# Start-up and first projection of the trunk: loading of the small vectors, input DMA queues, when the x blocks are scaled and the gate weights split, and ordering edges on the Scalar and Vector queues

A Trainium2 kernel in Tile, reviewed for correctness before it was run.

## The reference

~~~python
import jax, jax.numpy as jnp
from jax import lax
import numpy as np
D_MODEL = 1024
BATCH = 1
SEQ = 1024
DEPTH = 1
N_MIXERS = 2
D_FF = 4 * D_MODEL
EPS = 1e-6
GLA_HEADS = 4
GLA_DK = D_MODEL // 2
GLA_DV = D_MODEL
GLA_HEAD_K = GLA_DK // GLA_HEADS
GLA_HEAD_V = GLA_DV // GLA_HEADS
GLA_GATE_RANK = 16
GLA_GATE_NORM = 16.0
GLA_CHUNK = 64
GLA_IN = 2 * GLA_DK + 2 * GLA_DV + GLA_GATE_RANK
FOX_HEADS = 16
FOX_HEAD_DIM = D_MODEL // FOX_HEADS
FOX_BLOCK = 128
FOX_IN = 3 * D_MODEL + FOX_HEADS + D_MODEL
kernel_name = "gla_fox_interleaved_hybrid"
def rms_norm(x, g):
    xf = x.astype(jnp.float32)
    y = xf * lax.rsqrt(jnp.mean(xf * xf, axis=-1, keepdims=True) + EPS)
    return (y * g.astype(jnp.float32)).astype(x.dtype)
def sqrelu_mlp(h, w1, w2):
    return jnp.square(jax.nn.relu(h @ w1)) @ w2
def gla_mixer(h, w_in, w_gk_up, b_gk, g_onorm, w_out):
    B, S, _ = h.shape
    C = GLA_CHUNK
    N = S // C
    proj = h @ w_in
    q, k, v, r, gk_low = jnp.split(
        proj, [GLA_DK, 2 * GLA_DK, 2 * GLA_DK + GLA_DV, 2 * GLA_DK + 2 * GLA_DV], axis=-1)
    log_a = jax.nn.log_sigmoid((gk_low @ w_gk_up + b_gk).astype(jnp.float32)) / GLA_GATE_NORM
    def to_chunks(t, dh):
        return t.astype(jnp.float32).reshape(B, N, C, GLA_HEADS, dh).transpose(1, 0, 3, 2, 4)
    qc = to_chunks(q, GLA_HEAD_K) * (GLA_HEAD_K ** -0.5)
    kc = to_chunks(k, GLA_HEAD_K)
    vc = to_chunks(v, GLA_HEAD_V)
    gc = to_chunks(log_a, GLA_HEAD_K)
    causal = jnp.tril(jnp.ones((C, C), dtype=bool))
    def step(state, inp):
        qb, kb, vb, gb = inp
        b = jnp.cumsum(gb, axis=-2)
        o_inter = jnp.einsum('bhck,bhkv->bhcv', qb * jnp.exp(b), state)
        diff = b[:, :, :, None, :] - b[:, :, None, :, :]
        decay = jnp.exp(jnp.where(causal[:, :, None], diff, -jnp.inf))
        attn = jnp.einsum('bhik,bhjk,bhijk->bhij', qb, kb, decay)
        o_intra = jnp.einsum('bhij,bhjv->bhiv', attn, vb)
        b_last = b[:, :, -1:, :]
        k_dec = kb * jnp.exp(b_last - b)
        state = state * jnp.exp(b_last[:, :, 0, :])[..., None] + jnp.einsum('bhck,bhcv->bhkv', k_dec, vb)
        return state, o_inter + o_intra
    state0 = jnp.zeros((B, GLA_HEADS, GLA_HEAD_K, GLA_HEAD_V), jnp.float32)
    _, o = lax.scan(step, state0, (qc, kc, vc, gc))
    o = o.transpose(1, 0, 3, 2, 4).reshape(B, S, GLA_HEADS, GLA_HEAD_V).astype(h.dtype)
    o = rms_norm(o, g_onorm).reshape(B, S, GLA_DV)
    return (o * jax.nn.silu(r)) @ w_out
def fox_mixer(h, w_in, b_f, g_q, g_k, w_out):
    B, S, _ = h.shape
    H, Dh = FOX_HEADS, FOX_HEAD_DIM
    nb = S // FOX_BLOCK
    proj = h @ w_in
    q, k, v, f_logit, o_gate = jnp.split(
        proj, [D_MODEL, 2 * D_MODEL, 3 * D_MODEL, 3 * D_MODEL + H], axis=-1)
    q = rms_norm(q.reshape(B, S, H, Dh), g_q).transpose(0, 2, 1, 3)
    k = rms_norm(k.reshape(B, S, H, Dh), g_k).transpose(0, 2, 1, 3)
    v = v.reshape(B, S, H, Dh).transpose(0, 2, 1, 3)
    log_f = jax.nn.log_sigmoid((f_logit + b_f).astype(jnp.float32))
    c = jnp.cumsum(log_f, axis=1).transpose(0, 2, 1)
    scale = Dh ** -0.5
    key_pos = jnp.arange(S)
    q_blocks = q.reshape(B, H, nb, FOX_BLOCK, Dh).transpose(2, 0, 1, 3, 4)
    c_blocks = c.reshape(B, H, nb, FOX_BLOCK).transpose(2, 0, 1, 3)
    def attend(args):
        qb, cq, blk = args
        s = jnp.einsum('bhqd,bhkd->bhqk', qb, k).astype(jnp.float32) * scale
        s = s + cq[..., None] - c[:, :, None, :]
        q_pos = blk * FOX_BLOCK + jnp.arange(FOX_BLOCK)
        s = jnp.where(key_pos[None, :] <= q_pos[:, None], s, -jnp.inf)
        p = jax.nn.softmax(s, axis=-1)
        return jnp.einsum('bhqk,bhkd->bhqd', p.astype(v.dtype), v)
    o = lax.map(attend, (q_blocks, c_blocks, jnp.arange(nb)))
    o = o.transpose(1, 0, 3, 2, 4).reshape(B, S, D_MODEL)
    return (o * jax.nn.sigmoid(o_gate)) @ w_out
def setup_inputs(seed: int = 0) -> dict:
    key = jax.random.key(seed)
    ks = jax.random.split(key, 24)
    f32 = jnp.float32
    nrm = lambda k, shape, fan_in: jax.random.normal(k, shape, f32) * (fan_in ** -0.5)
    gain = lambda k, n: 1.0 + 0.05 * jax.random.normal(k, (n,), f32)
    return {
        "x": jax.random.normal(ks[0], (BATCH, SEQ, D_MODEL), f32),
        "l0_norm_mix": gain(ks[1], D_MODEL),
        "l0_w_in": nrm(ks[2], (D_MODEL, GLA_IN), D_MODEL),
        "l0_w_gk_up": nrm(ks[3], (GLA_GATE_RANK, GLA_DK), GLA_GATE_RANK),
        "l0_b_gk": 0.1 * jax.random.normal(ks[4], (GLA_DK,), f32),
        "l0_g_onorm": gain(ks[5], GLA_HEAD_V),
        "l0_w_out": nrm(ks[6], (GLA_DV, D_MODEL), GLA_DV),
        "l0_norm_ffn": gain(ks[7], D_MODEL),
        "l0_w_ff1": nrm(ks[8], (D_MODEL, D_FF), D_MODEL),
        "l0_w_ff2": nrm(ks[9], (D_FF, D_MODEL), D_FF),
        "l1_norm_mix": gain(ks[10], D_MODEL),
        "l1_w_in": nrm(ks[11], (D_MODEL, FOX_IN), D_MODEL),
        "l1_b_f": jax.random.uniform(ks[12], (FOX_HEADS,), f32, 1.0, 5.0),
        "l1_g_q": gain(ks[13], FOX_HEAD_DIM),
        "l1_g_k": gain(ks[14], FOX_HEAD_DIM),
        "l1_w_out": nrm(ks[15], (D_MODEL, D_MODEL), D_MODEL),
        "l1_norm_ffn": gain(ks[16], D_MODEL),
        "l1_w_ff1": nrm(ks[17], (D_MODEL, D_FF), D_MODEL),
        "l1_w_ff2": nrm(ks[18], (D_FF, D_MODEL), D_FF),
        "final_norm": gain(ks[19], D_MODEL),
    }
def reference(x, l0_norm_mix, l0_w_in, l0_w_gk_up, l0_b_gk, l0_g_onorm, l0_w_out,
              l0_norm_ffn, l0_w_ff1, l0_w_ff2,
              l1_norm_mix, l1_w_in, l1_b_f, l1_g_q, l1_g_k, l1_w_out,
              l1_norm_ffn, l1_w_ff1, l1_w_ff2, final_norm):
    layers = (
        (l0_norm_mix, (l0_w_in, l0_w_gk_up, l0_b_gk, l0_g_onorm, l0_w_out), l0_norm_ffn, l0_w_ff1, l0_w_ff2),
        (l1_norm_mix, (l1_w_in, l1_b_f, l1_g_q, l1_g_k, l1_w_out), l1_norm_ffn, l1_w_ff1, l1_w_ff2),
    )
    mixers = (gla_mixer, fox_mixer)
    for i in range(DEPTH):
        norm_mix, mix_params, norm_ffn, w1, w2 = layers[i]
        x = x + mixers[i % N_MIXERS](rms_norm(x, norm_mix), *mix_params)
        x = x + sqrelu_mlp(rms_norm(x, norm_ffn), w1, w2)
    return rms_norm(x, final_norm)
_drawn_inputs = setup_inputs
def setup_inputs(seed=0):
    import zlib
    import numpy as np
    out = dict(_drawn_inputs(seed))
    spreads = {}
    factors = {}
    for name, (base, spread) in spreads.items():
        noise = np.random.default_rng([zlib.crc32(name.encode()), seed]).standard_normal(out[name].shape)
        drawn = base * np.exp(spread * noise) if base else spread * noise
        out[name] = __import__('jax').numpy.asarray(drawn.astype(out[name].dtype))
    for name, factor in factors.items():
        out[name] = (out[name] * factor).astype(out[name].dtype)
    return out
~~~

## The kernel before

This version passed the check below.

Parts that the change does not touch are left out, as marked.

~~~python
from contextlib import ExitStack
import concourse.bass as bass
import concourse.tile as tile
from concourse import mybir
from concourse._compat import with_exitstack
from concourse.masks import make_identity
F32 = mybir.dt.float32
F32R = mybir.dt.float32r
BF16 = mybir.dt.bfloat16
U16 = mybir.dt.uint16
I32 = mybir.dt.int32
AF = mybir.ActivationFunctionType
ALU = mybir.AluOpType
P = 128
T = 1024
D = 1024
KT = D // P
TT = T // P
H = 4
DV = 256
FF = 4096
NF = FF // P
NC = FF // 1024
EPS = 1e-6
GN = 1.0 / 16.0
QS = 128.0 ** -0.5
MID = 63
LEVELS = (64, 32, 16, 8, 4, 2, 1)
RANGE = 960.0
def order_after(tc, inst, other, wait=True):
    kind = mybir.DependencyClass.Sync if wait else mybir.DependencyClass.NoSync
    tc.add_manual_dep(inst.ins, other.ins.name, mybir.DependencyInfo(kind, mybir.DependencyReason.DATA),
                      reason="order of phases")
@with_exitstack
def hybrid_trunk(ctx: ExitStack, tc: tile.TileContext, x, xT, w_head, w_r, w_gk, w_up,
                 w_out, w_ff1, w_ff2, vecs, g_fin, out):
    nc = tc.nc
    act, dve, pe, pool = nc.scalar, nc.vector, nc.tensor, nc.gpsimd
    sb = ctx.enter_context(tc.tile_pool(name="sb", bufs=1))
    dram = ctx.enter_context(tc.tile_pool(name="dram", bufs=1, space=bass.MemoryType.DRAM))
    ps = ctx.enter_context(tc.tile_pool(name="ps", bufs=1, space=bass.MemoryType.PSUM))
    BUFS = dict(big=8, hq=4, vx=8, raw=2, wa=6, wb=4, g4=6, at=1, wup=1, st=8, mm=3, gl=5)
    SHAPE = dict(big=[P, 2048], hq=[P, 2048], at=[P, 512], wup=[P, 512], st=[P, 16], mm=[P, 512], gl=[P, 512])
    count = [0]
    def new(tag, dtype=F32):
        count[0] += 1
        pool_ = ps if tag in ("mm", "gl") else sb
        return pool_.tile(SHAPE.get(tag, [P, 1024]), dtype, tag=tag, bufs=BUFS[tag], name=f"{tag}{count[0]}")
    def f32(ap):
        return ap.bitcast(F32)
    def mm(o, w, m, start, stop, partial=False):
        pe.matmul(o, w, m, start=start, stop=stop, skip_group_check=partial)
    def mm3(o, whi, wlo, mhi, mlo, start, stop, partial=False):
        mm(o, whi, mhi, start, False, partial)
        mm(o, whi, mlo, False, False, partial)
        mm(o, wlo, mhi, False, stop, partial)
    last = {}
    def split(hi, lo, src):
        last["split"] = act.activation(hi, src, AF.Copy)
        dve.tensor_tensor(lo, src, f32(hi), op=ALU.subtract)
    vec = sb.tile([P, 30], F32, name="vec")
    act.preload_act_table_set("natural_log_exp_and_others")
    ones = sb.tile([P, P], F32, name="ones")
    dve.memset(ones, 1.0)
    g_mix, b_gk, g_on, g_ffn = vec[:, 0:8], vec[:, 8:12], vec[:, 12:14], vec[:, 14:22]
    one, eps, nb_gk = vec[:, 22:23], vec[:, 23:24], vec[:, 24:28]
    pool.memset(one, 1.0)
    pool.memset(eps, EPS)
    ident = sb.tile([P, P], F32, name="ident")
    make_identity(nc, ident)
    cmask = sb.tile([P, 1, P], F32, name="cmask")
    pool.memset(cmask, 1.0)
    pool.affine_select(cmask[:, 0, :], cmask[:, 0, :], [[1, P]], ALU.is_ge, 0.0, base=0, channel_multiplier=-1)
    top = sb.tile([P, 8 * H], F32, name="top")
    def rstd_of(y, ss, n, cnt):
        m, t = new("st")[:, 0:n], new("st")[:, 0:n]
        act.activation(y, ss, AF.Ln, scale=1.0 / cnt, bias=eps)
        act.activation(y, y, AF.Exp, scale=-0.5)
        dve.tensor_scalar(m, ss, -0.5 / cnt, -0.5 * EPS, op0=ALU.mult, op1=ALU.add)
        if n == 1:
            dve.scalar_tensor_tensor(t, y, y, m, op0=ALU.mult, op1=ALU.mult)
        else:
            dve.tensor_tensor(t, y, y, op=ALU.mult)
            dve.tensor_tensor(t, t, m, op=ALU.mult)
        dve.scalar_tensor_tensor(y, t, 1.5, y, op0=ALU.add, op1=ALU.mult)
    def bc(ap, shape):
        return ap.to_broadcast(shape)
    def run(general):
        stat = {n: sb.tile([P, w], F32, tag=n, bufs=1, name=f"{n}{int(general)}")
                for n, w in dict(ss1=8, rstd1=8, ss2=8, rstd2=8, rstd3=8, tok=32, est=96).items()}
        ss1, rstd1, ss2, rstd2, rstd3 = (stat[n] for n in ("ss1", "rstd1", "ss2", "rstd2", "rstd3"))
        r_sq, r_qs, r_neg, r_ss = (stat["tok"][:, 8 * n:8 * n + 8] for n in range(4))
        e_in, e_out, e_mid = (stat["est"][:, 32 * n:32 * n + 32].rearrange("p (h c) -> p h c", c=TT) for n in range(3))
        def half(hf):
            return slice(hf * 512, hf * 512 + 512)
        BANK = "UVUVUWU"
        USUAL, PLAIN = (0, 1, 2, 3, 4, 5, 6), (0, 5, 1, 2, 3, 4, 6)
        PART = ("11", "22", "12", "12", "22", "11", "21")
        ADD, SUB = ALU.add, ALU.subtract
        def form(s_form, late):
            if late:
                f = [list(e) for e in form(s_form, False)]
                f[4][1], f[2][1] = f[2][1][1:], f[2][1][:1]
                return f
            if s_form:
                return (("11", ()), ("t", (("t", "21", ADD, "22"),)), ("t", (("t", "t", SUB, "11"), ("21", "11", SUB, "21"))),
                        ("t", (("t", "12", SUB, "t"),)), ("21", ()), ("12", ()), ("22", ()))
            return (("11", ()), ("t", (("t", "12", SUB, "11"),)), ("t", (("t", "22", SUB, "t"), ("12", "22", SUB, "12"))),
                    ("22", ()), ("12", ()), ("21", ()), ("t", (("t", "21", SUB, "t"),)))
        def kl(tile_):
            return tile_.rearrange("p (k l t) -> p k l t", k=2, l=2)
        class Side:
            def __init__(self, s_form, blocks, eng, temp, made=None, late=False):
                self.s_form, self.form, self.blocks, self.eng, self.temp, self.made = (
                    s_form, form(s_form, late), blocks, eng, temp, made)
            def ap(self, name, kp, n):
                if name == "t" and "t" not in self.blocks:
                    self.blocks["t"] = self.temp()
                return self.blocks[name](kp, n)
            def sums(self, n):
                for kp in (0, 2):
                    for o, x_, op, y_ in self.form[n][1]:
                        self.eng.tensor_tensor(*(self.ap(b, kp, 2) for b in (o, x_, y_)), op=op)
            def split(self, n):
                out = []
                for kh in range(2):
                    v = kl(new("big", F32R))
                    split(v[:, :, 0, :], v[:, :, 1, :], self.ap(self.form[n][0], 2 * kh, 2))
                    out.append(v)
                if self.made:
                    self.made(n, out)
                return out
        def in_tile(tile_):
            v = tile_.rearrange("p (k t) -> p k t", t=512)
            return lambda kp, n: v[:, kp:kp + n, :]
        def in_pair(units):
            vs = [u.rearrange("p (k t) -> p k t", t=512) for u in units]
            return lambda kp, n: vs[kp // 2][:, kp % 2:kp % 2 + n, :]
        W_TAGS = {True: {"11": "wa", "21": "wa", "22": "wb", "12": "wb"},
                  False: {"11": "wb", "12": "wa", "22": "wa", "21": "wb"}}
        def weight_side(s_form, src, eng, first_tag=None, late=False):
            side = Side(s_form, {}, eng, lambda: in_pair([new("wa"), new("wa")]), late=late)
            def load(name):
                tag = first_tag if first_tag and name == "11" else W_TAGS[s_form][name]
                units = [new(tag), new(tag)]
                side.blocks[name] = in_pair(units)
                for kh in range(2):
                    src(int(name[0]) - 1, int(name[1]) - 1, kh, units[kh])
            side.load = load
            return side
        def pair_temp():
            return in_pair([new("raw"), new("raw")])
        bank = {}
        def step(n, lhs, rhs, sink, by_lane=False, between={}, fine=False):
            b = BANK[n]
            def product(lane, kp):
                kh, k = kp // 2, kp % 2
                if n in (0, 1, 5) and kp == 0:
                    bank[b, lane] = new("gl" if b == "U" or lane == 0 else "mm")
                ls = slice(lane * P, lane * P + P)
                mm3(bank[b, lane], lhs[kh][:, k, 0, ls], lhs[kh][:, k, 1, ls], rhs[kh][:, k, 0, :], rhs[kh][:, k, 1, :],
                    n in (0, 1, 5) and kp == 0, n in (3, 5, 6) and kp == 3, True)
                if kp == 3:
                    sink(n, lane, bank[b, lane])
            if by_lane:
                for lane in range(4):
                    for kp in range(4):
                        product(lane, kp)
                        for f in between.get((lane, kp), ()):
                            f()
            elif fine:
                for kp in range(4):
                    for lane in range(4):
                        product(lane, kp)
            else:
                for kh in range(2):
                    for lane in range(4):
                        product(lane, 2 * kh)
                        product(lane, 2 * kh + 1)
        def chunks_of(plan, ops, hooks, sinks, last_by_lane=False, turns={}):
            def operand(i, at):
                which, order = plan[i][2], plan[i][4]
                w, x_ = plan[i][which], plan[i][1 - which]
                made = {}
                for turn in turns.get((i, at), ("W", "n", "x", "X") if which == 0 else ("x", "X", "W", "n")):
                    if turn == "x":
                        x_.sums(order[at])
                    elif turn == "X":
                        made[1 - which] = x_.split(order[at])
                    elif turn == "w":
                        w.sums(order[at])
                    elif turn == "W":
                        made[which] = w.split(order[at])
                    elif at < 6:
                        w.sums(order[at + 1])
                return made[0], made[1]
            def load(i, names):
                if i < len(plan):
                    w = plan[i][plan[i][2]]
                    for name in names[w.s_form]:
                        w.load(name)
            if not ops:
                ops.append(operand(0, 0))
            for i, (_, _, _, sink, order) in enumerate(plan):
                for at, n in enumerate(order):
                    for f in hooks.get((i, at), ()):
                        f()
                    cur = ops.pop(0)
                    if at == 5:
                        load(i + 1, {True: ("11", "12"), False: ("11", "12", "22")})
                    if at == 6:
                        load(i + 1, {True: ("21", "22"), False: ("21",)})
                    nxt = (i, at + 1) if at < 6 else (i + 1, 0)
                    if nxt[0] < len(plan):
                        ops.append(operand(*nxt))
                    for f in hooks.get((i, at, "then"), ()):
                        f()
                    here = {k[2:]: v for k, v in hooks.items() if len(k) == 4 and k[:2] == (i, at)}
                    final_step = last_by_lane and (i, at) == (len(plan) - 1, 6)
                    step(n, *cur, sinks.get((i, at), sink), bool(here) or final_step, here, (i, at) in fine_steps)
        fine_steps = set()
        def from_qk(a, b, kh, dst):
            kt = 4 * b + 2 * kh
            d3 = dst.rearrange("p (k f) -> p k f", k=2)
            nc.sync.dma_start(d3[:, :, 0:P], w_head[0, kt // 2].rearrange("p (k n) -> p k n", k=2)[:, :, a * P:a * P + P])
            for k in range(2):
                nc.sync.dma_start(d3[:, k, P:].rearrange("p (h c) -> p h c", c=P),
                                  w_head[1:H, a][:, :, (kt + k) * P:(kt + k + 1) * P].rearrange("h p c -> p h c"))
        def from_v(a, b, kh, dst):
            kt = 4 * b + 2 * kh
            d3 = dst.rearrange("p (k f) -> p k f", k=2)
            for i in range(2):
                h = 2 * a + i
                if h == 0:
                    s3 = w_head[0, kt // 2].rearrange("p (k n) -> p k n", k=2)[:, :, 256:512]
                else:
                    s3 = w_head[h, 2 + b][:, 2 * kh * DV:(2 * kh + 2) * DV].rearrange("p (k n) -> p k n", k=2)
                nc.sync.dma_start(d3[:, :, i * DV:i * DV + DV], s3)
        def x_piece(kt, n, hf):
            return xT[kt * P:(kt + n) * P, half(hf)].rearrange("(k p) t -> p k t", p=P)
        wqk = weight_side(True, from_qk, dve, late=True)
        xv = [[dram.tile([P, 2048], F32, name=f"xv{n}{kh}{int(general)}") for kh in range(2)] for n in range(8)]
        X12 = 7
        def keep(n, tiles):
            for kh in range(2):
                nc.sync.dma_start(xv[n][kh], tiles[kh].rearrange("p k l t -> p (k l t)").bitcast(F32))
        xq = Side(False, {}, dve, pair_temp, made=lambda n, tiles: n not in (0, 5) and keep(n, tiles), late=True)
        def scaled(raw, kt):
            act.activation(raw, raw, AF.Copy, scale=g_mix[:, kt:kt + 1])
        def scaled_split(hi, lo, raw, kt, on_act=True):
            g = g_mix[:, kt:kt + 1]
            if on_act:
                act.activation(hi, raw, AF.Copy, scale=g)
            else:
                dve.tensor_scalar(hi, raw, g, None, op0=ALU.mult)
            dve.scalar_tensor_tensor(lo, raw, g, f32(hi), op0=ALU.mult, op1=ALU.subtract)
        def load_x(name):
            i, j = int(name[0]) - 1, int(name[1]) - 1
            units = [new("vx"), new("vx")]
            xq.blocks[name] = in_pair(units)
            for kh in range(2):
                nc.sync.dma_start(units[kh].rearrange("p (k t) -> p k t", k=2), x_piece(4 * i + 2 * kh, 2, j))
            for kp in range(4):
                scaled(xq.blocks[name](kp, 1)[:, 0, :], 4 * i + kp)
        def first():
            xu, wu = [new("vx"), new("vx")], [new("wa"), new("wa")]
            xq.blocks["11"], wqk.blocks["11"] = in_pair(xu), in_pair(wu)
            xt, wt = ([kl(new("big", F32R)) for _ in range(2)] for _ in range(2))
            with tc.high_priority():
                for kt in range(4):
                    kh, k = kt // 2, kt % 2
                    xr, wr = xq.blocks["11"](kt, 1)[:, 0, :], wqk.blocks["11"](kt, 1)[:, 0, :]
                    nc.scalar.dma_start(xr, xT[kt * P:kt * P + P, 0:512])
                    if kt == 0 and not general:
                        nc.scalar.dma_start(vec[:, 0:22], vecs)
                    nc.sync.dma_start(wr[:, 0:P], w_head[0, kh][:, k * 512:k * 512 + P])
                    nc.sync.dma_start(wr[:, P:].rearrange("p (h c) -> p h c", c=P),
                                      w_head[1:H, 0][:, :, kt * P:kt * P + P].rearrange("h p c -> p h c"))
                for kt in range(4):
                    kh, k = kt // 2, kt % 2
                    xr, wr = xq.blocks["11"](kt, 1)[:, 0, :], wqk.blocks["11"](kt, 1)[:, 0, :]
                    scaled_split(xt[kh][:, k, 0, :], xt[kh][:, k, 1, :], xr, kt, on_act=kt > 0)
                    split(wt[kh][:, k, 0, :], wt[kh][:, k, 1, :], wr)
            for kt in range(4):
                scaled(xq.blocks["11"](kt, 1)[:, 0, :], kt)
            return [wt, xt]
        if not general:
            warm = new("gl")
            for _ in range(10):
                mm(warm[:, 0:P], ones, ones, True, True)
        ops_a = [first()]
        if not general:
            pool.tensor_scalar(nb_gk, b_gk, -1.0, None, op0=ALU.mult)
        wgu, wgs = new("g4"), new("g4", F32R)
        wgr, wur = wgu[:, 0:128], wgu[:, 512:1024]
        nc.sync.dma_start(wgr, w_gk)
        load_x("21")
        wqk.load("12")
        load_x("12")
        wqk.load("22")
        wqk.load("21")
        load_x("22")
        nc.sync.dma_start(wur, w_up.unsqueeze(0).to_broadcast([8, 16, 512]))
        wgr3 = wgr.rearrange("p (k r) -> p k r", r=16)
        wgs5 = wgs.rearrange("p (k g b r) -> p k g b r", k=8, g=4, b=2)
        for g in range(4):
            split(wgs5[:, :, g, 0, :], wgs5[:, :, g, 1, :], wgr3)
        wus = new("wup", F32R)
        def split_up():
            act.activation(wus, wur, AF.Copy)
            for r0 in (32, 96):
                rs = slice(r0, r0 + 32)
                dve.tensor_tensor(wus[rs, :], wur[rs, :], f32(wus[rs, :]), op=ALU.subtract)
        box = {}
        def gk_rows(part):
            pg = new("mm")
            for kt in range(KT):
                for hl in range(2):
                    mm(pg, wgs[:, kt * P:(kt + 1) * P], part(kt, hl), kt == 0 and hl == 0, kt == KT - 1 and hl == 1)
            return pg
        def token_rms(ts):
            for t in ts:
                xr = new("g4")
                nc.sync.dma_start(xr, x[t * P:(t + 1) * P, :])
                act.activation(xr, xr, AF.Square, accum_out=ss1[:, t:t + 1])
            if TT - 1 in ts:
                rstd_of(rstd1, ss1, 8, D)
                dve.tensor_tensor(r_sq, rstd1, rstd1, op=ALU.mult)
                dve.tensor_scalar(r_qs, r_sq, QS, None, op0=ALU.mult)
                dve.tensor_scalar(r_neg, rstd1, -1.0, None, op0=ALU.mult)
                dve.tensor_scalar(r_ss, r_sq, QS * QS / DV, None, op0=ALU.mult)
        qk, part = {}, {}
        def qk_view(a, h):
            if (a, h // 2) not in qk:
                qk[a, h // 2] = new("hq")
            return qk[a, h // 2][:, (h % 2) * T:(h % 2) * T + T]
        def qk_into(n, lane, p_):
            d = qk_view(int(PART[n][0]) - 1, lane)[:, half(int(PART[n][1]) - 1)]
            with tc.high_priority():
                if n in (3, 4, 5):
                    dve.tensor_tensor(d, p_, d, op=ALU.add)
                else:
                    act.activation(d, p_, AF.Copy)
        v = {}
        def v_into(n, lane, p_):
            a, e = int(PART[n][0]) - 1, int(PART[n][1]) - 1
            t = 4 * e + lane
            if t not in v:
                v[t] = new("vx")
            d, r = v[t][:, half(a)], r_sq[:, t:t + 1]
            with tc.high_priority():
                if n in (3, 4, 5):
                    dve.scalar_tensor_tensor(d, p_, r, d, op0=ALU.mult, op1=ALU.add)
                else:
                    box["v"] = act.activation(d, p_, AF.Copy, scale=r)
        class KeptX:
            s_form = False
            def __init__(self):
                self.tiles = {}
            def sums(self, n):
                pass
            def split(self, n):
                out = self.tiles[n] = [kl(new("big", F32R)) for _ in range(2)]
                for kh in range(2):
                    if n in (0, 5):
                        split(out[kh][:, :, 0, :], out[kh][:, :, 1, :], xq.blocks["21" if n else "11"](2 * kh, 2))
                    else:
                        nc.sync.dma_start(out[kh].rearrange("p k l t -> p (k l t)").bitcast(F32), xv[n][kh])
                if n in (0, 5):
                    keep(n, out)
                return out
        def spread_rms(hf):
# ... lines 373 to 375 left out
            for c in range(4):
                cs = slice(c * P, c * P + P)
                dve.tensor_scalar(dg[:, cs], ident, rstd1[:, hf * 4 + c:hf * 4 + c + 1], None, op0=ALU.mult)
                mm(pb[:, cs], ones, dg[:, cs], True, True)
            act.activation(rbc, pb, AF.Copy)
            if hf == 0:
                box["gk"] = new("g4", F32R)
            raw, gk = box["raw"][hf], box["gk"][:, half(hf)]
            dst = raw if hf == 0 else dg
            dve.tensor_tensor(dst, raw, rbc, op=ALU.mult)
            act.activation(gk, dst, AF.Copy)
            dve.tensor_tensor(gk[64:128, :], dst[64:128, :], f32(gk[64:128, :]), op=ALU.subtract)
        def chunks(ap):
            return ap.rearrange("p (c t) -> p c t", t=P)
        def gate_in(h, hf, bank_tag):
            zp = new(bank_tag)
            mm(zp, wus[:, h * P:(h + 1) * P], box["gk"][:, half(hf)], True, True)
            u = new("g4")
            l, r = u[:, 0:512], u[:, 512:1024]
            act.activation(l, zp, AF.Abs, bias=b_gk[:, h:h + 1])
            act.activation(r, zp, AF.Relu, scale=-1.0, bias=nb_gk[:, h:h + 1])
            box["u", h, hf] = l, r
        def gate(h, hf):
            l, r = box.pop(("u", h, hf))
            order_after(tc, act.activation(l, l, AF.Exp, scale=-1.0), last["split"], wait=False)
            act.activation(l, l, AF.Ln, bias=one)
            for c in range(4):
                cs = slice(c * P, c * P + P)
                dve.tensor_tensor_scan(l[:, cs], r[:, cs], l[:, cs], 0.0, op0=ALU.add, op1=ALU.add)
            return l, r
        def prep_fast(h, hf):
# ... lines 407 to 418 left out
        def prep_general(h, hf):
# ... lines 420 to 431 left out
            for s in LEVELS:
                nb = 64 // s
                L = new("raw")
# ... lines 435 to 449 left out
            L = new("raw")
# ... lines 451 to 457 left out
        def pair_cols(a, pair, c):
            qk_view(a, 2 * pair)
            return qk[a, pair].rearrange("p (h t) -> p h t", h=2)[:, :, c * P:c * P + P]
        def two(ap, pair):
            return ap[:, pair * 256:pair * 256 + 256].rearrange("p (h t) -> p h t", h=2)
        ops_c = {}
# ... lines 464 to 491 left out
        def new_state(c):
# ... lines 493 to 500 left out
            Z = state["Z"]
            S = new("g4")
# ... lines 503 to 516 left out
        def outputs(c):
            ah = ops_c[c][0]
            S = state.get("S")
# ... lines 520 to 528 left out
            with tc.high_priority():
                for h in range(H):
                    vs = slice(h * DV, h * DV + DV)
                    act.activation(on[:, vs], o[h // 2][:, (h % 2) * DV:(h % 2) * DV + DV], AF.Square, accum_out=ss[:, h:h + 1])
                act.activation(y, ss, AF.Ln, scale=r_ss[:, c:c + 1], bias=eps)
                act.activation(y, y, AF.Exp, scale=-0.5)
                dve.tensor_scalar(m, ss, r_ss[:, c:c + 1], EPS, op0=ALU.mult, op1=ALU.add)
                dve.tensor_tensor(t2, y, y, op=ALU.mult)
                dve.scalar_tensor_tensor(t2, t2, -0.5, m, op0=ALU.mult, op1=ALU.mult)
                dve.scalar_tensor_tensor(y, t2, 1.5, y, op0=ALU.add, op1=ALU.mult)
                for h in range(H):
                    vs = slice(h * DV, h * DV + DV)
# ... lines 541 to 543 left out
        def outputs_T(c, bank_tag):
            on = ops_c.pop(c)
            for j in range(2):
# ... lines 547 to 549 left out
                for pair in range(2):
                    act.activation(pair_cols(j, pair, c), two(tp, pair), AF.Copy, scale=g_on[:, j:j + 1])
        wr, wraw, rr, xt_, rbank = {}, {}, {}, {}, {}
        PLAIN_AT = {(0, 0): 0, (1, 0): 5, (1, 1): 3, (0, 1): X12}
        def load_wr(a, kq, tag):
            raw = new(tag)
            for k in range(2):
                nc.sync.dma_start(raw[:, half(k)].rearrange("p (f c) -> p f c", c=P),
                                  w_r[4 * a:4 * a + 4, :, (2 * kq + k) * P:(2 * kq + k + 1) * P].rearrange("f p c -> p f c"))
            wraw[a, kq] = raw
        def split_wr(a, kq):
            raw = wraw.pop((a, kq))
            w = kl(new("big", F32R))
            split(w[:, :, 0, :], w[:, :, 1, :], raw.rearrange("p (k f) -> p k f", k=2))
            wr[a, kq] = w
        def load_xt(t, i):
            u = new("wb", F32R)
            u3 = u.rearrange("p (k c) -> p k c", c=P)
            for kh in range(2):
                src = xv[PLAIN_AT[i, t // 4]][kh].rearrange("p (k t) -> p k t", t=512)
                nc.sync.dma_start(u3[:, 4 * kh:4 * kh + 4, :].bitcast(F32), src[:, :, (t % 4) * P:(t % 4) * P + P])
            xt_[t, i] = u3
        def r_part(t, n):
            a, i = (((0, 0), (1, 0), (1, 1), (0, 1)) if t else ((0, 0), (0, 1), (1, 0), (1, 1)))[n]
            if i == 0:
                rbank[a] = new("mm")
            u = xt_[t, i]
            for k in range(4):
                kt = 4 * i + k
                w = wr[a, kt // 2][:, kt % 2]
                mm3(rbank[a], u[:, 2 * k, :], u[:, 2 * k + 1, :], w[:, 0, :], w[:, 1, :], kt == 0, kt == 7)
            if i == 1:
                if t not in rr:
                    rr[t] = new("raw")
                s, p_ = rr[t][:, half(a)], rbank[a]
                act.activation(s, p_, AF.Exp, scale=r_neg[:, t:t + 1])
                act.activation(s, s, AF.Ln, bias=one)
                act.activation(s, s, AF.Exp, scale=-1.0)
                dve.scalar_tensor_tensor(s, p_, r_qs[:, t:t + 1], s, op0=ALU.mult, op1=ALU.mult)
        def g(f, *args):
            return lambda: f(*args)
        xlive = {}
        xq_split = xq.split
        def remember(n):
            xlive[n] = xq_split(n)
            return xlive[n]
        xq.split = remember
        xlive[0] = ops_a[0][1]
        xk = KeptX()
        def gk_first():
            pg = gk_rows(lambda kt, hl: xlive[0 if kt < 4 else 5][kt % 4 // 2][:, kt % 2, hl, :])
            u = new("g4")
            box["raw"] = [u[:, 0:512]]
            act.activation(u[:, 0:512], pg, AF.Copy)
        def x12_load():
            box["x12"] = [new("raw"), new("g4")]
            for kh in range(2):
                nc.sync.dma_start(box["x12"][kh].rearrange("p (k t) -> p k t", k=2), x_piece(2 * kh, 2, 1))
        def x12_split():
            for kh in range(2):
                raw, hi, lo = box["x12"][kh], new("g4", F32R), new("g4" if kh else "raw", F32R)
                for k in range(2):
                    scaled_split(hi[:, half(k)], lo[:, half(k)], raw[:, half(k)], 2 * kh + k)
                box["x12"][kh] = hi, lo
                d = xv[X12][kh].rearrange("p (k l t) -> p k l t", k=2, l=2)
                for hl in range(2):
                    nc.sync.dma_start(d[:, :, hl, :], f32(box["x12"][kh][hl]).rearrange("p (k t) -> p k t", k=2))
        def gk_second():
            box["raw"].append(gk_rows(lambda kt, hl: box["x12"][kt // 2][hl][:, half(kt % 2)] if kt < 4
                                      else xk.tiles[3][kt % 4 // 2][:, kt % 2, hl, :]))
        wv = weight_side(True, from_v, dve, late=True)
        fine_steps.add((0, 0))
        hooks = {(0, 1): (gk_first,), (0, 3): (split_up,),
                 (0, 4): (g(token_rms, range(0, 4)),), (0, 5): (g(token_rms, range(4, 8)),),
                 (1, 0, 0, 3): (g(spread_rms, 0),),
                 (1, 2): (x12_load,), (1, 4): (x12_split,), (1, 5): (gk_second, g(spread_rms, 1))}
        if not general:
            hooks.update({(1, 0, 2, 3): (g(gate_in, 0, 0, "mm"), g(gate_in, 1, 0, "mm")),
                          (1, 0, 3, 3): (g(gate_in, 2, 0, "mm"),),
                          (1, 1, 0, 1): (g(gate_in, 3, 0, "mm"), g(prep_fast, 0, 0)),
                          (1, 2): (x12_load,),
                          (1, 2, "then"): (g(prep_fast, 1, 0),), (1, 3, "then"): (g(prep_fast, 2, 0),),
                          (1, 4): (), (1, 4, "then"): (g(prep_fast, 3, 0), x12_split),
                          (1, 5): (gk_second, g(spread_rms, 1)) + tuple(g(load_wr, 0, kq, "wa") for kq in range(4)),
                          (1, 6): tuple(g(f, a, kq, *tag) for f, a, kq, tag in
                                        [(split_wr, 0, kq, ()) for kq in range(4)]
                                        + [(load_wr, 1, kq, ("wa" if kq > 1 else "raw",)) for kq in range(4)]),
                          (1, 6, 2, 1): (g(gate_in, 0, 1, "mm"), g(prep_fast, 0, 1)),
                          (1, 6, 3, 1): (g(operands, 0, "mm"),)})
        chunks_of([(wqk, xq, 0, qk_into, PLAIN), (xk, wv, 1, v_into, PLAIN)], ops_a, hooks, {},
                  turns={(0, 1): "XW", (0, 2): "xXwWn"})
        last_v = box["v"]
        if general:
            for a in range(2):
                for kq in range(4):
                    load_wr(a, kq, "wa")
                    split_wr(a, kq)
        load_xt(0, 0)
        load_xt(0, 1)
        if not general:
            for kq in range(4):
                split_wr(1, kq)
        v_split(0)
        for n in range(4):
            r_part(0, n)
        for c in range(TT):
            if c == 4 and not general:
                over = new("st")
                dve.tensor_reduce(over[:, 0:1], top, axis=mybir.AxisListType.X, op=ALU.max)
                dve.tensor_scalar(over[:, 1:2], over[:, 0:1], RANGE, None, op0=ALU.is_gt)
                pf = new("gl")
                mm(pf[:, 0:1], ones, over[:, 1:2], True, True)
                dve.tensor_copy(flag, pf[:, 0:1])
            if general:
                if c % 4 == 0:
                    for h in range(H):
# ... lines 666 to 674 left out
            if more:
                v_split(c + 1)
                r_part(c + 1, 1)
                if not general:
                    if c + 1 < H:
                        gate_in(c + 1, 1, "gl")
# ... lines 681 to 687 left out
        def from_out(a, b, kh, dst):
            nc.sync.dma_start(dst.rearrange("p (h n) -> p h n", h=2),
                              w_out[4 * b + 2 * a:4 * b + 2 * a + 2, :, half(kh)].rearrange("h p n -> p h n"))
        def from_up(c):
            def bring(a, b, kh, dst):
                for k in range(2):
                    k0 = (4 * b + 2 * kh + k) * P
                    nc.sync.dma_start(dst[:, k * 512:k * 512 + 512].rearrange("p (f j) -> p f j", j=P),
                                      w_ff1[8 * c + 4 * a:8 * c + 4 * a + 4, :, k0:k0 + P].rearrange("f p j -> p f j"))
            return bring
# ... lines 698 to 704 left out
        def load_x1(t):
            x1[t] = new("vx")
            order_after(tc, nc.sync.dma_start(x1[t], x[t * P:(t + 1) * P, :]), last_v)
        def onto_x1(n, lane, p_):
            e, dh = int(PART[n][0]) - 1, int(PART[n][1]) - 1
            xd = x1[4 * e + lane][:, half(dh)]
# ... lines 711 to 743 left out
        def hidden_into(hd):
            def hidden(n, lane, p_):
                name = ("11", "22", "21", "21", "22", "11", "12")[n]
                if name not in hd:
# ... lines 748 to 763 left out
        xw = [[dram.tile([P, 2048], F32, name=f"xw{n}{kh}{int(general)}") for kh in range(2)] for n in range(7)]
# ... lines 765 to 767 left out
        class Stored:
            s_form = False
            def sums(self, n):
                pass
            def split(self, n):
                out = []
                for kh in range(2):
# ... lines 775 to 780 left out
        ROW = ("g4", "g4", "g4", "g4", "g4", "raw", "raw", "hq")
        def final(n, lane, p_):
            e, dh = int(PART[n][0]) - 1, int(PART[n][1]) - 1
            t = 4 * e + lane
# ... lines 785 to 810 left out
        for c in range(NC):
            plan.append((weight_side(True, from_up(c), pool if c else dve), Stored() if c else xside, 0, hidden_into(hd[c]), PLAIN))
            plan.append((Side(True, hd[c], dve, pair_temp), weight_side(False, from_down(c), pool), 1,
                         onto_x1 if c < NC - 1 else final, USUAL))
        def norm_after(last, e):
            def then(n, lane, p_):
                onto_x1(n, lane, p_)
                if n == last:
# ... lines 819 to 829 left out
    flag = sb.tile([P, 1], I32, name="flag")
# ... lines 831 to 873 left out
def kernel(**inputs):
# ... lines 875 to 878 left out
    args = {n: nc.dram_tensor(f"in_{n}", a.shape, mybir.dt.from_np(a.dtype), kind="ExternalInput").ap()
            for n, a in arrays.items()}
    args["out"] = nc.dram_tensor("out_y", (T, D), F32, kind="ExternalOutput").ap()
# ... lines 882 to 886 left out
~~~

## The change

The change shortens the start of the first projection. The gain and bias vectors are loaded once at the top, the first x and weight pieces are spread differently over the two hardware DMA queues, and each x block is multiplied by the norm gain only just before its first sum or split instead of at load time. Splitting the gate weights moves behind the second x operand. Order-only edges keep less urgent Scalar and Vector work, such as PSUM evacuation, row squares and late sums, behind the splits that feed the next products.

~~~diff
--- before.py
+++ after.py
@@ -56,17 +56,20 @@
         mm(o, wlo, mhi, False, stop, partial)
     last = {}
     def split(hi, lo, src):
         last["split"] = act.activation(hi, src, AF.Copy)
-        dve.tensor_tensor(lo, src, f32(hi), op=ALU.subtract)
+        last["low"] = dve.tensor_tensor(lo, src, f32(hi), op=ALU.subtract)
     vec = sb.tile([P, 30], F32, name="vec")
+    with tc.high_priority():
+        nc.scalar.dma_start(vec[:, 0:22], vecs)
     act.preload_act_table_set("natural_log_exp_and_others")
     ones = sb.tile([P, P], F32, name="ones")
     dve.memset(ones, 1.0)
     g_mix, b_gk, g_on, g_ffn = vec[:, 0:8], vec[:, 8:12], vec[:, 12:14], vec[:, 14:22]
     one, eps, nb_gk = vec[:, 22:23], vec[:, 23:24], vec[:, 24:28]
     pool.memset(one, 1.0)
     pool.memset(eps, EPS)
+    pool.tensor_scalar(nb_gk, b_gk, -1.0, None, op0=ALU.mult)
     ident = sb.tile([P, P], F32, name="ident")
     make_identity(nc, ident)
     cmask = sb.tile([P, 1, P], F32, name="cmask")
     pool.memset(cmask, 1.0)
@@ -112,19 +115,26 @@
         class Side:
             def __init__(self, s_form, blocks, eng, temp, made=None, late=False):
                 self.s_form, self.form, self.blocks, self.eng, self.temp, self.made = (
                     s_form, form(s_form, late), blocks, eng, temp, made)
+                self.first, self.late = lambda n, kh: None, late
             def ap(self, name, kp, n):
                 if name == "t" and "t" not in self.blocks:
                     self.blocks["t"] = self.temp()
                 return self.blocks[name](kp, n)
             def sums(self, n):
                 for kp in (0, 2):
+                    self.first(n, kp // 2)
                     for o, x_, op, y_ in self.form[n][1]:
-                        self.eng.tensor_tensor(*(self.ap(b, kp, 2) for b in (o, x_, y_)), op=op)
+                        op = self.eng.tensor_tensor(*(self.ap(b, kp, 2) for b in (o, x_, y_)), op=op)
+                        if n == 4 and self.late:
+                            order_after(tc, op, last["low"], wait=False)
+                        last["sum"] = op
             def split(self, n):
                 out = []
                 for kh in range(2):
+                    if not self.form[n][1]:
+                        self.first(n, kh)
                     v = kl(new("big", F32R))
                     split(v[:, :, 0, :], v[:, :, 1, :], self.ap(self.form[n][0], 2 * kh, 2))
                     out.append(v)
                 if self.made:
@@ -182,9 +192,11 @@
                 which, order = plan[i][2], plan[i][4]
                 w, x_ = plan[i][which], plan[i][1 - which]
                 made = {}
                 for turn in turns.get((i, at), ("W", "n", "x", "X") if which == 0 else ("x", "X", "W", "n")):
-                    if turn == "x":
+                    if callable(turn):
+                        turn()
+                    elif turn == "x":
                         x_.sums(order[at])
                     elif turn == "X":
                         made[1 - which] = x_.split(order[at])
                     elif turn == "w":
@@ -245,9 +257,9 @@
             for kh in range(2):
                 nc.sync.dma_start(xv[n][kh], tiles[kh].rearrange("p k l t -> p (k l t)").bitcast(F32))
         xq = Side(False, {}, dve, pair_temp, made=lambda n, tiles: n not in (0, 5) and keep(n, tiles), late=True)
         def scaled(raw, kt):
-            act.activation(raw, raw, AF.Copy, scale=g_mix[:, kt:kt + 1])
+            return act.activation(raw, raw, AF.Copy, scale=g_mix[:, kt:kt + 1])
         def scaled_split(hi, lo, raw, kt, on_act=True):
             g = g_mix[:, kt:kt + 1]
             if on_act:
                 act.activation(hi, raw, AF.Copy, scale=g)
@@ -259,39 +271,38 @@
             units = [new("vx"), new("vx")]
             xq.blocks[name] = in_pair(units)
             for kh in range(2):
                 nc.sync.dma_start(units[kh].rearrange("p (k t) -> p k t", k=2), x_piece(4 * i + 2 * kh, 2, j))
-            for kp in range(4):
-                scaled(xq.blocks[name](kp, 1)[:, 0, :], 4 * i + kp)
+        def scale_x(kh, *names):
+            for name in names:
+                for kp in (2 * kh, 2 * kh + 1):
+                    op = scaled(xq.blocks[name](kp, 1)[:, 0, :], 4 * (int(name[0]) - 1) + kp)
+                    if name != "21":
+                        order_after(tc, op, last[{"11": "split", "12": "split", "22": "sums"}[name]], wait=False)
         def first():
             xu, wu = [new("vx"), new("vx")], [new("wa"), new("wa")]
             xq.blocks["11"], wqk.blocks["11"] = in_pair(xu), in_pair(wu)
             xt, wt = ([kl(new("big", F32R)) for _ in range(2)] for _ in range(2))
             with tc.high_priority():
                 for kt in range(4):
                     kh, k = kt // 2, kt % 2
                     xr, wr = xq.blocks["11"](kt, 1)[:, 0, :], wqk.blocks["11"](kt, 1)[:, 0, :]
-                    nc.scalar.dma_start(xr, xT[kt * P:kt * P + P, 0:512])
-                    if kt == 0 and not general:
-                        nc.scalar.dma_start(vec[:, 0:22], vecs)
+                    nc.sync.dma_start(xr, xT[kt * P:kt * P + P, 0:512])
                     nc.sync.dma_start(wr[:, 0:P], w_head[0, kh][:, k * 512:k * 512 + P])
-                    nc.sync.dma_start(wr[:, P:].rearrange("p (h c) -> p h c", c=P),
-                                      w_head[1:H, 0][:, :, kt * P:kt * P + P].rearrange("h p c -> p h c"))
+                    q_ = nc.scalar if kt < 2 else nc.sync
+                    q_.dma_start(wr[:, P:].rearrange("p (h c) -> p h c", c=P),
+                                 w_head[1:H, 0][:, :, kt * P:kt * P + P].rearrange("h p c -> p h c"))
                 for kt in range(4):
                     kh, k = kt // 2, kt % 2
                     xr, wr = xq.blocks["11"](kt, 1)[:, 0, :], wqk.blocks["11"](kt, 1)[:, 0, :]
                     scaled_split(xt[kh][:, k, 0, :], xt[kh][:, k, 1, :], xr, kt, on_act=kt > 0)
                     split(wt[kh][:, k, 0, :], wt[kh][:, k, 1, :], wr)
-            for kt in range(4):
-                scaled(xq.blocks["11"](kt, 1)[:, 0, :], kt)
             return [wt, xt]
         if not general:
             warm = new("gl")
             for _ in range(10):
                 mm(warm[:, 0:P], ones, ones, True, True)
         ops_a = [first()]
-        if not general:
-            pool.tensor_scalar(nb_gk, b_gk, -1.0, None, op0=ALU.mult)
         wgu, wgs = new("g4"), new("g4", F32R)
         wgr, wur = wgu[:, 0:128], wgu[:, 512:1024]
         nc.sync.dma_start(wgr, w_gk)
         load_x("21")
@@ -302,13 +313,14 @@
         load_x("22")
         nc.sync.dma_start(wur, w_up.unsqueeze(0).to_broadcast([8, 16, 512]))
         wgr3 = wgr.rearrange("p (k r) -> p k r", r=16)
         wgs5 = wgs.rearrange("p (k g b r) -> p k g b r", k=8, g=4, b=2)
-        for g in range(4):
-            split(wgs5[:, :, g, 0, :], wgs5[:, :, g, 1, :], wgr3)
         wus = new("wup", F32R)
+        def split_gate():
+            for g in range(4):
+                split(wgs5[:, :, g, 0, :], wgs5[:, :, g, 1, :], wgr3)
         def split_up():
-            act.activation(wus, wur, AF.Copy)
+            order_after(tc, act.activation(wus, wur, AF.Copy), last["split"], wait=False)
             for r0 in (32, 96):
                 rs = slice(r0, r0 + 32)
                 dve.tensor_tensor(wus[rs, :], wur[rs, :], f32(wus[rs, :]), op=ALU.subtract)
         box = {}
@@ -321,9 +333,9 @@
         def token_rms(ts):
             for t in ts:
                 xr = new("g4")
                 nc.sync.dma_start(xr, x[t * P:(t + 1) * P, :])
-                act.activation(xr, xr, AF.Square, accum_out=ss1[:, t:t + 1])
+                order_after(tc, act.activation(xr, xr, AF.Square, accum_out=ss1[:, t:t + 1]), last["split"], wait=False)
             if TT - 1 in ts:
                 rstd_of(rstd1, ss1, 8, D)
                 dve.tensor_tensor(r_sq, rstd1, rstd1, op=ALU.mult)
                 dve.tensor_scalar(r_qs, r_sq, QS, None, op0=ALU.mult)
@@ -337,11 +349,15 @@
         def qk_into(n, lane, p_):
             d = qk_view(int(PART[n][0]) - 1, lane)[:, half(int(PART[n][1]) - 1)]
             with tc.high_priority():
                 if n in (3, 4, 5):
-                    dve.tensor_tensor(d, p_, d, op=ALU.add)
+                    op = dve.tensor_tensor(d, p_, d, op=ALU.add)
+                    if n == 5 and lane:
+                        order_after(tc, op, last["s1" if lane == 1 else "s1_low"], wait=False)
                 else:
-                    act.activation(d, p_, AF.Copy)
+                    op = act.activation(d, p_, AF.Copy)
+                    if n == 0:
+                        order_after(tc, op, last["split"], wait=False)
         v = {}
         def v_into(n, lane, p_):
             a, e = int(PART[n][0]) - 1, int(PART[n][1]) - 1
             t = 4 * e + lane
@@ -589,8 +605,9 @@
         def g(f, *args):
             return lambda: f(*args)
         xlive = {}
         xq_split = xq.split
+        xq.first = lambda n, kh: scale_x(kh, *{5: ("21",), 1: ("11", "12"), 2: ("22",)}.get(n, ()))
         def remember(n):
             xlive[n] = xq_split(n)
             return xlive[n]
         xq.split = remember
@@ -636,9 +653,10 @@
                                         + [(load_wr, 1, kq, ("wa" if kq > 1 else "raw",)) for kq in range(4)]),
                           (1, 6, 2, 1): (g(gate_in, 0, 1, "mm"), g(prep_fast, 0, 1)),
                           (1, 6, 3, 1): (g(operands, 0, "mm"),)})
         chunks_of([(wqk, xq, 0, qk_into, PLAIN), (xk, wv, 1, v_into, PLAIN)], ops_a, hooks, {},
-                  turns={(0, 1): "XW", (0, 2): "xXwWn"})
+                  turns={(0, 1): ("X", split_gate, "W"), (0, 2): ("x", "X", "w", "W", lambda: last.update(sums=last["split"], s1=last["sum"], s1_low=last["low"]), "n"),
+                         (0, 3): ("W", "x", "X", "n")})
         last_v = box["v"]
         if general:
             for a in range(2):
                 for kq in range(4):
~~~

## The check

The check is the build for the chip, then a run in the instruction-level simulator with its race detector on. The run must end, and the outputs must be finite and agree with the reference within bounds. The ways it can end:

A. it passes
B. a data race: two accesses to the same memory (SBUF, PSUM or DRAM) that nothing orders, a PSUM bank conflict among them
C. a semaphore race: a wait that different increments can meet, or an increment or clear that is not ordered with a wait and can change what the wait sees
D. deadlock or hang: instructions wait on each other for ever, whether the build finds the cycle, the simulator stops, or the run times out
E. NaN or inf turns up in an output or on the way
F. wrong values: finite, but they differ from the reference by more than the check allows
G. a read of memory that was never written or still holds another tile's data, or an access out of bounds
H. the build refuses the kernel: no space, an operand or instruction that the hardware rules do not allow, or a check of the builder such as low-precision accumulation
I. the chip stops the program with an error

## The review, before the run

**Scaling exactly once (wrong values).** This is the largest semantic move, because `load_x` no longer scales and `first()` no longer scales "11" in place. The hook `xq.first` maps n=5 to "21", n=1 to "11" and "12", and n=2 to "22". It is called from `sums` for every n, and from `split` only under `if not self.form[n][1]`. A double scale would therefore need both `sums(5)` and `split(5)` on `xq`, since the form of n=5 has no sums. Step (0,1) is n=5 in `PLAIN`, and its turns `("X", split_gate, "W")` contain no "x", so "21" is scaled once.

For n=1, "x" scales "11" and "12" before t = 12 − 11, and `split(1)` skips the hook because its form has a sum. n=2 behaves the same way for "22". `operand(0, 0)` is never called, because `ops_a` is already filled. The gain index `4 * (int(name[0]) - 1) + kp` gives 0–3 for "11" and "12", and 4–7 for "21" and "22", as before.

**Readers of the raw blocks.** `first()` reads unscaled "11" and applies the gain inside `scaled_split`. `gk_first` reads split tiles only. `xq.sums(4)`, `split(3)` and `KeptX.split(0)`/`split(5)` all come later than the scaling. The in-place scale of "11" after the reads in `first()` is a WAR that Tile tracks.

**Python details.** `self.first, self.late = lambda n, kh: None, late` parses as a pair. In `sums`, `op=op` is evaluated before `op` is rebound. `callable(turn)` is false for strings.

**Keys of `last`.** `operand(0, 2)` runs the lambda setting "sums", "s1" and "s1_low". It is traced before the n=5 sinks of step (0,1) and before `scale_x(…, "22")` in operand (0,3). In the general run each key is rewritten inside that run before it is used: `first()` resets "split" and "low", and `sums(1)` resets "sum". No new edge points back to the first run.

**Order-only edges.** With `wait=False` an edge must not stand in for a data wait. Every pair sits on one engine: ACT behind ACT splits; DVE behind "low", "s1" or "s1_low". No pair shares data. `wqk.sums(4)` touches 11 and 21, while the preceding low part reads t. `xq.sums(4)` follows a split of the weight's 21. The n=5 sinks touch W banks and `hq`. Real dependences are still tracked separately.

**Deadlock.** Every edge runs from an earlier traced instruction to a later one, so slots are what remain.
- big (8): steps 0 and 5 hold 4+4. Operand (0,2) needs four, freed by step 0 and `gk_first`; neither waits for a W sink.
- PSUM: U takes 4 gl and W0 reuses the `warm` slot. `pg` and then W1–W3 share 3 mm. W1–W3 are held until `s1`/`s1_low`, which need no V bank, so V follows.
- g4 (6): `wgu`, `wgs` and the gate rows hold 3. `split_up` frees `wgu` before the `token_rms` tiles. The later first write of `wgs` keeps its place in the tag's order.
- wa, wb, raw and vx counts do not change.

**`vec`.** The DMA writes columns 0–21, the memsets write 22 and 23, and `nb_gk` is written after the tracked load. It is now done once, outside `run`, so the general run sees it too.

**Gate weights.** `split_gate` is traced in operand (0,1), before `gk_first` at hook (0,1) reads `wgs`. `split_up` still precedes `gate_in`.

**Step (0,3).** `("W", "x", "X", "n")` still splits the weight's t before `sums(3)` overwrites it.

**DMA queues.** Moving loads between `nc.sync` and `nc.scalar` changes no ordering that the code relies on; Tile waits on each completion.

**Numerics.** The operations and their operands are the same as before; only the order of independent work moves.

**Least trust:** the edges on the n=5 sinks (`last["s1" if lane == 1 else "s1_low"]`). They hold PSUM banks behind work of the next operand. The slot count above closes the cycle they might have formed.

Chances: A 0.89, B 0.02, C 0.01, D 0.03, E 0.01, F 0.02, G 0.01, H 0.01, I 0.00.

Forecast: A.

## The result

The version passed the check. It also gave the right result on a Trainium2 chip.

## Which parts matter

Each of these was run through the same check:

- the change without its part at lines 273 to 285 (from `nc.scalar.dma_start(xr, xT[kt * P:kt * P + P, 0:512])`) of the kernel before: gave wrong values ("output 0 (1, 1024, 1024): relative error 3.679e-02 (under 2e-2 is asked for); farthest at (0, 1, 176): 0.22179622948169708 for -0.017581913620233536")
- the change without its part at lines 341 to 640 (from `dve.tensor_tensor(d, p_, d, op=ALU.add)`) of the kernel before: was refused by the build ("  line 894, in kernel: with tile.TileContext(nc) as tc:")

## Why

**Each x block is scaled once.** The change removes the scaling from `load_x` and from the end of `first()`. It puts the scaling in `scale_x`, which is reached through `{5: ("21",), 1: ("11", "12"), 2: ("22",)}`.

`sums` calls the hook for every n. `split` calls it only under `if not self.form[n][1]:`. For `xq`, forms 1 and 2 have sums, so those blocks are scaled in `sums` alone. Form 5 has none, and the turns for (0, 1) hold no "x", so "21" is scaled in `split` alone. Block "11" is read raw by `first()`, whose `scaled_split` applies the gain itself. It is next scaled at n=1, before t = 12 − 11.

The first partial run bears on this point. It keeps the old lines 273 to 285, whose last two scale "11" in `first()`. The hook at n=1 then scales "11" again. The twice-scaled block enters t and also `KeptX.split(0)`, which feeds v. The gain is 1 plus 0.05 times a normal draw, so a second factor costs a few per cent. The run shows a relative error of 3.679e-02 against 2e-2, in finite values.

The same lines also hold the old queue choice and a second load of `vec`. The second load brings the same values, and the queue choice changes no value if the tracked waits hold. Double scaling is therefore the reading that the code supports, though the run did not separate the three.

**The gate weights keep their writer.** `wgs` is now written only inside `split_gate`, and its only call is in the turn `("X", split_gate, "W")`. `operand(0, 1)` is traced in trip (0, 0), ahead of that trip's `step` call, so before the hook (0, 1) runs `gk_first`, which reads `wgs`.

The second partial run drops the change's part at lines 341 to 640 of the kernel before, which holds these turns, the `xq.first` assignment and the edges in `qk_into`. `split_gate` is then defined and never called, while `gk_rows` still multiplies by `wgs`. The build refused it in `with tile.TileContext(nc) as tc:`. The one line printed does not give the reason. A tile that is read and never written is the visible candidate. Without the hook the x blocks used after the first step would also go unscaled, but that alone points to wrong values and not to a refusal.

**The order-only edges.** `order_after(..., wait=False)` adds order and no wait, so an edge must not replace a data wait. The pairs that can be traced share an engine and no data. "s1" and "s1_low" are set in the lambda of (0, 2), which is traced before the n=5 sinks of step (0, 1) use them. Had the lambda come later, the key would have been missing in the first run.

The tightest case is the n=5 sinks on lanes 1 to 3, which hold three W banks in "mm" behind the sums and low parts of n=1. Those need four "big" slots. Step 0 and `gk_first` free them, both earlier in code order, and neither waits for a W sink. V, which comes later, needs the W banks, and nothing in front of the sinks needs V. No run with these edges alone left out is shown.

**`vec`.** One load at the top precedes the writer of `nb_gk`, and Tile tracks that dependence.

**Not settled.** No run isolates the queue split, the single edges or the new turn for (0, 3). Whether the check's inputs took the general path is not shown.

## On a chip

This version gave the right result on a Trainium2 chip, so for the inputs used the chip agrees with the pass. The Trainium skill's page "VectorE: DVE Perf Modes" says that order on one engine does not make a read after a write safe without a wait, so an order-only edge cannot stand in for a data wait. No traced pair shares data, which rests on the code. Nothing shown says whether the chip run took the general path, or whether the new order saves time.

## The review in hindsight

The forecast was right. The deciding step was the count of scalings: "`split` only under `if not self.form[n][1]`", together with the removal of the scaling at the end of `first()`. The first partial run is consistent with this being a live risk: with those lines kept the values go wrong, though it did not separate the scaling from the other lines. The check that `split_gate` is traced in operand (0,1) before `gk_first` reads `wgs` also covered part of what the second partial run takes away, although that run's cause is not printed.

The place named as deserving least trust, the edges on the n=5 sinks, was closed by a slot count that agrees with the pass. No run tests those edges alone, so the count is consistent with the evidence but not proved by it. No step of the review is shown to be wrong.

## What to carry to other kernels

When an in-place scaling moves from the load to the first use, list every block and count its scalings along every path that reaches it, and check that the old place is gone. A gain close to 1 applied twice can give finite values a few per cent off, which a test for NaN or inf does not catch and a comparison with the reference can. When a tile's only writer moves into a function that a schedule table calls, check that the table calls it before the first reader is traced. Before adding an edge that only orders two instructions, check that they run on one engine, that no data dependence relies on the edge, and that it closes no cycle, counting the slots and banks that the later instruction holds.
